# A change to a kernel

A Trainium2 kernel in raw Bass. Each change is traced through the code before it is run; then its result is given, and at the end why.

## The inputs

From the reference program:

~~~python
D_MODEL = 1024
BATCH = 1
SEQ = 256
DEPTH = 1
MEM_LEN = 256
ROPE_THETA = 500000.0
EPS = 1e-6
NEG = -1e30
Q_BLOCK = 128
N_BRANCH = 3
BRANCH_WIDTH = 512
A_HEADS = 8
A_HEAD_DIM = 64
A_ROT = A_HEAD_DIM // 4
IDX_HEADS = 8
IDX_DIM = 64
IDX_ROT = IDX_DIM // 4
TOPK_MAX = 256
B_HEADS = 8
B_NOPE = 64
B_ROPE = 32
B_VDIM = 64
B_QK = B_NOPE + B_ROPE
B_Q_RANK = 384
B_KV_RANK = 256
M_HEADS = 4
M_HEAD_DIM = 128
SPLITS = (
    A_HEADS * A_HEAD_DIM,
    A_HEADS * A_HEAD_DIM,
    A_HEADS * A_HEAD_DIM,
    IDX_HEADS * IDX_DIM,
    IDX_DIM,
    IDX_HEADS,
    BRANCH_WIDTH,
    B_Q_RANK,
    B_KV_RANK,
    B_ROPE,
    BRANCH_WIDTH,
    M_HEADS * M_HEAD_DIM,
    BRANCH_WIDTH,
    N_BRANCH * D_MODEL,
)
D_IN = (4 * A_HEADS * A_HEAD_DIM + IDX_DIM + IDX_HEADS + BRANCH_WIDTH
        + B_Q_RANK + B_KV_RANK + B_ROPE + BRANCH_WIDTH
        + M_HEADS * M_HEAD_DIM + BRANCH_WIDTH + N_BRANCH * D_MODEL)
CHUNK = 64
DA_HEADS = 4
DA_QK_DIM = D_MODEL // 16
def setup_inputs(seed=0):
    out = dict(first_inputs(seed))
    for name, value in second_inputs(seed + 1).items():
        if name != "x":
            out[name + "_2"] = value
    return out
def setup_inputs(seed=0):
    import zlib
    import numpy as np
    out = dict(_drawn_inputs(seed))
    spreads = {}
    factors = {'g_qn_a': 4.446,
     'g_kn_a': 7.616,
     'g_cq': 5.809,
     'g_ckv': 5.054,
     'g_qn_b': 5.232,
     'g_kn_b': 5.168,
     'g_mem': 8.0,
     'g_qn_m': 6.777,
     'g_kn_m': 7.871,
     'da_out_norm_2': 2.77,
     'norm_cross_2': 8.0,
     'norm_mem_2': 4.029,
     'cross_q_norm_2': 8.0,
     'cross_k_norm_2': 5.317,
     'b_group_2': 28.64,
     'b_expert_2': 29.377,
     'gla_out_norm_2': 4.15,
     'norm_ffn_2': 8.0}
    for name, (base, spread) in spreads.items():
        noise = np.random.default_rng([zlib.crc32(name.encode()), seed]).standard_normal(out[name].shape)
        drawn = base * np.exp(spread * noise) if base else spread * noise
        out[name] = __import__('jax').numpy.asarray(drawn.astype(out[name].dtype))
    for name, factor in factors.items():
        out[name] = (out[name] * factor).astype(out[name].dtype)
    return out
~~~

## The kernel

This version passes the check below. Parts that the changes do not touch are left out, as marked.

~~~python
import math
from contextlib import ExitStack
import numpy as np
import concourse.bass as bass
from concourse import mybir
F32 = mybir.dt.float32
I32 = mybir.dt.int32
BF16 = mybir.dt.bfloat16
U32 = mybir.dt.uint32
ALU = mybir.AluOpType
ACT = mybir.ActivationFunctionType
AX_X = mybir.AxisListType.X
P = 128
D = 1024
S = 256
TT = S // P
KD = D // P
# ... lines 18 to 29 left out
GROUPS = N_EXPERTS // GROUP
# ... lines 31 to 33 left out
RING = 4
STREAM = 10
IN_QA, IN_KI, IN_ZA, IN_CQ, IN_CKV, IN_ZB, IN_QM, IN_ZM, IN_GATES = 0, 2048, 2120, 2632, 3016, 3304, 3816, 4328, 4840
PJ_QA, PJ_KA, PJ_VA, PJ_QI, PJ_KI, PJ_WI, PJ_CKV, PJ_KR, PJ_CQ, PJ_QM, PJ_W = 0, 512, 1024, 1536, 2048, 2112, 2120, 2376, 2408, 2792, 3304
GC_NORM, GC_MEM, GC_MIX, GC_CROSS, GC_MEM2, GC_CQ, GC_CKV, GC_GATEB, GC_FFN, GC_N = 0, 8, 16, 24, 32, 40, 43, 45, 47, 55
GB_A, GB_B, GB_M, GB_DA, GB_DAO, GB_GLAO, GB_X, GB_ROUTE, GB_LAM, GB_N = 0, 128, 320, 576, 704, 832, 960, 1472, 1508, 1764
def two_block_layer(nc, A, out):
    ctx = ExitStack()
    with ctx:
        def sb(name, cols, dt=F32, parts=P):
            return ctx.enter_context(nc.sbuf_tensor(name, [parts, cols], dt))
        def sem(name):
            return ctx.enter_context(nc.semaphore(name))
# ... lines 47 to 56 left out
        XT = BIG2[:, 3328:5376]
        R1 = sb("R1", TT * D)
        R2 = sb("R2", KD * S)
        R4 = sb("R4", 1536)
        R5 = sb("R5", 4096)
# ... lines 62 to 66 left out
        before = sb("before", P, BF16)
# ... lines 68 to 84 left out
        SM, EX = SME[:, 0:1024], SME[:, 1024:2048]
# ... lines 86 to 90 left out
        RS = sb("RS", 32)
        SMALL = sb("SMALL", 80)
# ... lines 93 to 100 left out
        XT3, R2T = kt(XT[:, :], KD), kt(R2[:, :], KD)
        PJ3 = PJ[:, 0:TT * PJ_W].rearrange("p (t n) -> p t n", t=TT)
        QB = R4[:, :].rearrange("p (t n) -> p t n", t=TT)
        KB = R2[:, 0:1536].rearrange("p (t h d) -> p t h d", t=TT, h=8)
# ... lines 105 to 120 left out
        LZ, LA, LG_, LSUM = (T[:, i * 512:(i + 1) * 512] for T in (SM, EX) for i in range(2))
# ... lines 122 to 127 left out
        TH = [R3[:, h * 1024:(h + 1) * 1024] for h in range(2)]
# ... lines 129 to 143 left out
        R_den, R_full = rt(492, TT), rt(494, 1)
        R_gate, R_over = rt(496, TT, 32), rt(560, TT, 32)
        SELH = rt(624, TT, 16).bitcast(BF16)
        R_rs = SMALL[:, 76:78]
        M_xt = kt(R1[:, 0:1024], KD)
# ... lines 149 to 154 stand in the diff
        AUX = [ctx.enter_context(nc.psum_tensor(f"AUX{i}", [P, 512], F32)) for i in range(4)]
        SB0, TB, OB = 0, 2, 3
        slot_landed = [sem(f"slot_landed{i}") for i in range(RING)]
        gains_landed = sem("gains_landed")
        small_landed = sem("small_landed")
# ... lines 160 to 181 left out
        kb_joined = sem("kb_joined")
        pads_cleared = sem("pads_cleared")
        relu_used = sem("relu_used")
        masked = sem("masked")
        exped = sem("exped")
# ... lines 187 to 192 stand in the diff
        decay_e = sem("decay_e")
        gla_products = sem("gla_products")
        gla_padded = sem("gla_padded")
        mix_ready = sem("mix_ready")
        router_scaled = sem("router_scaled")
# ... lines 198 to 242 left out
        chunks = [
# ... lines 244 to 280 left out
        for h in range(2):
            chunks.append((f"wcq{h}", 512, [(0, cols(A["w_cq_2"][0], h * 512, h * 512 + 512))]))
        for h in range(2):
            chunks.append((f"wco{h}", 512, [(0, cols(A["w_co_2"][0], h * 512, h * 512 + 512))]))
        chunk_at = {name: c for c, (name, _, _) in enumerate(chunks)}
        landed_value, seen = [], [0] * RING
        for c, (_, _, parts) in enumerate(chunks):
            seen[c % RING] += 16 * len(parts)
            landed_value.append(seen[c % RING])
        def slot_of(name):
            c = chunk_at[name]
            width = chunks[c][1]
            k = SLOT // width
            return slots[c % RING][:, 0:k * width].rearrange("p (k n) -> p k n", k=k)
        acc_no, aux_no, aux_uses, last_job = {}, {}, [0] * 4, {}
        def wait_full(eng, key):
            if key in acc_no:
                n = acc_no[key]
                eng.wait_ge(acc_full[n % 2], n // 2 + 1)
                return ACC[n % 2]
# ... lines 301 to 306 stand in the diff
                eng.wait_ge(acc_free[n % 2], n // 2 + 1)
            else:
                b, n = aux_no[key]
                eng.wait_ge(aux_free[b], n + 1)
        def free_sem(key):
            return acc_free[acc_no[key] % 2] if key in acc_no else aux_free[aux_no[key][0]]
        units = {
            "A": [(t, h) for h in range(4) for t in range(TT)],
            "B": [(t, h) for h in range(4) for t in range(TT)],
            "M": [(None, h) for h in range(4)],
# ... lines 317 to 319 left out
        scales = {"A": 64 ** -0.5, "B": 96 ** -0.5, "M": 128 ** -0.5, "DA": 64 ** -0.5, "C": 256 ** -0.5}
        first_unit, n_units = {}, 0
        for name in ("A", "B", "M", "DA", "C"):
            first_unit[name] = n_units
            n_units += len(units[name])
# ... lines 325 to 376 left out
        def _(pe):
            def acc(key):
                n = len(acc_no)
                acc_no[key] = n
                if n >= 2:
                    pe.wait_ge(acc_free[n % 2], n // 2)
                return ACC[n % 2], acc_full[n % 2]
# ... lines 384 to 390 left out
            def wait_chunk(name):
                c = chunk_at[name]
                pe.wait_ge(slot_landed[c % RING], landed_value[c])
# ... lines 394 to 415 left out
            def project_t(name, rhs, tiles=4, m=P, after=None, k=KD, a=0, key=None):
                wait_chunk(name)
                bank, full = acc(key or name)
                w = slot_of(name)
                for j in range(tiles):
                    for i in range(k):
                        mm = nc.tensor.matmul(bank[0:m, j * S:(j + 1) * S], w[:, i, a + j * P:a + j * P + m],
                                              rhs[:, i, :], start=(i == 0), stop=(i == k - 1))
                        if (j, i) == (tiles - 1, k - 1):
                            mm.then_inc(full, 1)
                        if after:
                            after(j * k + i + 1, tiles * k)
                last_job[name] = key or name
# ... lines 429 to 462 left out
            def attend(name, a=0, b=None):
                score, value, dims = branches[name]
                U = len(units[name])
                for s in range(a, U + 3 if b is None else b):
# ... lines 467 to 487 left out
                    if s >= 3:
                        u = first_unit[name] + s - 3
                        t, h = units[name][s - 3]
                        nk = keys_of(t)
                        wait_drained(pe, ("T", u))
                        bank, full = aux(OB, ("O", u))
                        p = buf(PT, u)
                        for d in range(dims):
                            for j in range(nk // P):
                                first, last = j == 0, j == nk // P - 1
                                if name == "DA":
                                    mm = nc.tensor.matmul(bank[:, 0:P], p[:, j * P:(j + 1) * P], value(j, h, d),
                                                          start=first, stop=last)
                                elif name in ("A", "B"):
                                    for i in range(2):
                                        mm = nc.tensor.matmul(bank[64 * i:64 * i + 64, i * P:(i + 1) * P],
                                                              value(j, h, d)[:, 64 * i:64 * i + 64],
                                                              p[:, j * 256 + i * P:j * 256 + (i + 1) * P],
                                                              start=first, stop=last)
                                else:
# ... lines 508 to 513 stand in the diff
                    if done == begin + 1:
                        for key in ready:
                            wait_drained(pe, key)
                    upto = a + (b - a) * max(done - begin, 0) // (total - begin)
                    while at[0] < upto:
                        attend(name, at[0], at[0] + 1)
                        at[0] += 1
                return after
# ... lines 522 to 529 left out
            branches = {
                "A": (padded_score, lambda j, h, d: PJ3[:, j, PJ_VA + P * h:PJ_VA + P * h + P], 1),
                "B": (plain_score(lambda t, h, i: QBT[0:96, 2 * h + i, t * P:(t + 1) * P],
# ... lines 533 to 584 left out
            project("ka", XT3)
            project("va", XT3)
            project_t("za", XT3)
# ... lines 588 to 592 left out
            project_t("zb", XT3, after=spread("A", 0, 11, begin=7, ready=tiles + ["va"]))
            project("qm", XT3)
            pe.wait_ge(roped, 2)
            for t in range(TT):
                for g in range(2):
                    turn(g, ("qb", t, g))
# ... lines 599 to 625 stand in the diff
            pe.wait_ge(mem2_landed, 16)
            for t in range(TT):
                for g in range(2):
                    turn(2 * t + g, ("mem2", t, g))
            def merged_half(i):
# ... lines 631 to 636 left out
            project("ckv0", R2T, after=lambda done, total: turn_rows("x1", 1) if done == total - 3 else None)
            wait_turned("x1")
            project_t("gr", XT3, tiles=1, m=16)
            project_t("gqk", XT3)
            wait_drained(pe, "gr")
            bank, full = acc("gate_z")
            for h in range(2):
                mm = nc.tensor.matmul(bank[:, h * S:(h + 1) * S], GW[:, h * P:(h + 1) * P], GRT[:, :],
# ... lines 645 to 737 left out
            def start_sum(t, last):
                wait_drained(pe, last)
# ... lines 740 to 800 left out
            for head in range(4):
                if head < 3:
                    attend("C", 4 + head, 5 + head)
                wait_drained(pe, ("O", first_unit["C"] + head))
# ... lines 805 to 837 left out
            def expert_rows(bank, g, kind, done):
# ... lines 839 to 845 left out
                mm.then_inc(done, 1)
            for g in range(GROUPS):
# ... lines 848 to 877 left out
                for h in range(2):
                    pe.wait_ge(moe_out[h], g + 1)
                    for t in range(TT):
                        last = g == GROUPS - 1
# ... lines 882 to 887 left out
            with pe.If(fullest > CAP):
# ... lines 889 to 897 left out
                with pe.Fori(0, N_EXPERTS) as e:
                    for s in range(3):
                        pe.wait_ge(all_landed[s], e * 16 + 16)
                    for t in range(TT):
# ... lines 902 to 913 left out
                        for k in range(4):
                            for h in range(2):
                                mm = nc.tensor.matmul(ACC[t][:, h * 512:(h + 1) * 512], M_hidt[:, k, :],
# ... lines 917 to 920 left out
        def _(sp):
            sp.dma_start(R1v, rows(A["mem"])).then_inc(mem_landed, 16)
            for dst, src in gains:
                sp.dma_start(dst, src).then_inc(gains_landed, 16)
            sp.dma_start(pos_i[:, :], A["positions"][0].rearrange("(t p) -> p t", p=P),
# ... lines 926 to 932 stand in the diff
                    if c == 0:
                        sp.dma_start(dst[:, 0:4, :], src[:, 0:4, :]).then_inc(first_landed, 16)
                        dst, src = dst[:, 4:KD, :], src[:, 4:KD, :]
                    sp.dma_start(dst, src).then_inc(slot_landed[c % RING], 16)
                if c == 0:
                    sp.dma_start(X3, rows(A["x"])).then_inc(x_landed, 16)
                if c == RING - 1:
# ... lines 940 to 946 stand in the diff
            for name, a, b in (("w_group_2", 32, 36), ("w_expert_2", 0, 32)):
                sp.dma_start(kt(WR, KD)[:, :, a:b], A[name][0].rearrange("(k p) n -> p k n", p=P)).then_inc(router_landed, 16)
            for g in range(GROUPS):
                for kind, w in enumerate((WG, WU, WD)):
                    for e in range(GROUP):
                        n = load_no(g, kind, e)
                        if n in (2, 3):
                            wait_full(sp, last_job[f"wcq{n - 2}"])
                        elif n == 4:
                            wait_full(sp, ("S", first_unit["C"] + 3))
                            wait_full(sp, ("T", first_unit["C"] + 3))
                        elif n in (6, 7):
                            sp.wait_ge(x3_done, n - 4)
                        elif n == 9:
                            wait_full(sp, ("x3", 1, 1))
                            sp.wait_ge(rows_scaled, 2)
                        elif n >= STREAM:
                            before_g, before_kind = (n - STREAM) // GROUP // 3, (n - STREAM) // GROUP % 3
                            sp.wait_ge((moe_gate, moe_up, moe_down[1])[before_kind], before_g + 1)
                        if (g, kind) != (GROUPS - 1, 2):
                            sp.dma_start(stream[n % STREAM], w[g * GROUP + e].rearrange("(p k) n -> p (k n)", p=P)).then_inc(
# ... lines 968 to 974 left out
            sp.wait_ge(flag_ready, 1)
            fullest = sp.value_load(FLAG[0:1, 0:1])
            with sp.If(fullest > CAP):
                sp.wait_ge(moe_down[1], GROUPS)
                for w, dst, landed in ((WG, all_gates[0], 0), (WU, all_gates[1], 1), (WD, all_down, 2)):
                    sp.dma_start(dst, w[0].rearrange("(p k) n -> p k n", p=P)).then_inc(all_landed[landed], 16)
                with sp.Fori(1, N_EXPERTS) as e:
                    srcs = [w[bass.ds(e, 1), :, :].rearrange("e (p k) n -> p (e k) n", p=P) for w in (WG, WU, WD)]
                    sp.wait_ge(all_gate, e * 2)
                    sp.dma_start(all_gates[0], srcs[0]).then_inc(all_landed[0], 16)
                    sp.dma_start(all_gates[1], srcs[1]).then_inc(all_landed[1], 16)
                    sp.wait_ge(all_added, e * 2)
                    sp.dma_start(all_down, srcs[2]).then_inc(all_landed[2], 16)
            for h in range(2):
                for t in range(TT):
                    sp.wait_ge(out_ready[t], h + 1)
                    sp.dma_start(out[0, t * P:(t + 1) * P, h * 512:(h + 1) * 512],
                                 OUT[:, t, h * 512:(h + 1) * 512]).then_inc(stored, 16)
            sp.wait_ge(stored, 32 * TT)
        @block.gpsimd
        def _(pool):
            steps = [0]
            def link(ins):
                steps[0] += 1
                ins.then_inc(pool_steps, 1)
                pool.wait_ge(pool_steps, steps[0])
# ... lines 1001 to 1044 left out
            for t in range(TT):
                for i in range(2):
                    last = g.tensor_copy(EX[:, t * P + 64 * i:t * P + 64 * i + 64], PJ3[:, t, PJ_KI:PJ_KI + 64])
            last.then_inc(roped, 1)
            wait_drained(pool, "ukv0")
            wait_drained(pool, "ukv1")
            for t in range(TT):
                g.tensor_copy(KB[:, t, :, 0:64], KNB[:, t, :, :])
                last = g.tensor_copy(KB[:, t, :, 64:96],
                                     PJ3[:, t, PJ_KR:PJ_KR + 32].unsqueeze(1).broadcast_to([P, 8, 32]))
            last.then_inc(kb_joined, 1)
            pool.wait_ge(heads_normed, 3)
            for t in range(TT):
                rope(heads(QB, t, 0, 8, 96), t, 64, 16, 1, 8)
                rope(KB[:, t, :, :], t, 64, 16, 1, 8)
            g.memset(SMALL[:, 72:73], 0.0).then_inc(roped, 1)
            pool.wait_ge(heads_normed, 4)
# ... lines 1062 to 1067 stand in the diff
            g.memset(ATT, 0.0)
            link(g.memset(causal[:, 128:256], 0.0))
            g.memset(causal[0:64, 192:256], NEG).then_inc(pads_cleared, 1)
            wait_full(pool, ("x1", 1, 1))
            wait_full(pool, ("x1", 1, 0))
            g.memset(ZT[:, :], 0.0).then_inc(pads_cleared, 1)
# ... lines 1074 to 1087 left out
        def _(act):
            a_ = nc.scalar
            steps = [0]
            def link(ins):
                steps[0] += 1
                ins.then_inc(act_steps, 1)
                act.wait_ge(act_steps, steps[0])
            def square_rows(n, src, junk, ready, tiles=range(TT)):
                for r in ready:
                    wait_drained(act, r) if r in acc_no else act.wait_ge(*r)
                for t in tiles:
                    last = a_.activation(junk[:, t, :], src[:, t, :], ACT.Square, scale=D ** -0.5,
                                         accum_out=SMALL[:, 64 + t:65 + t])
                last.then_inc(rows_squared, 1)
            sq_calls = [0]
            def square_heads(src, dst, w):
# ... lines 1104 to 1106 left out
                a_.activation(dst, src, ACT.Square, scale=w ** -0.5).then_inc(squares_ready, 1)
            def drain(key, pairs):
                bank = wait_full(act, key)
                for dst, src in pairs:
                    last = a_.activation(dst, src(bank), ACT.Copy)
                last.then_inc(free_sem(key), 1)
            def by_token(T3, c, width=512):
                return [(T3[:, t, c:c + width], lambda b, t=t: b[:, t * 512:t * 512 + width]) for t in range(TT)]
            def drain_turned(key, dst, n, rows_=P):
                t = key[1]
                drain(key, [(dst[0:rows_, :, t * P:(t + 1) * P],
                             lambda b: b[0:rows_, 0:n * P].rearrange("p (k q) -> p k q", k=n))])
            def drain_padded(key, dst):
# ... lines 1120 to 1123 left out
            def soften(name, a=0, b=None):
                U = len(units[name])
                for s in range(a, U + 2 if b is None else b):
                    if s < U:
# ... lines 1128 to 1131 left out
                        for i in range(2):
                            last = a_.activation(e[:, i, :], e[:, i, :], ACT.Exp, bias=stat(u, 0)[:, i:i + 1],
                                                 accum_out=stat(u, 1)[:, i:i + 1])
                        last.then_inc(exped, 1)
                    if s >= 2:
# ... lines 1137 to 1140 left out
                        if u >= 2:
                            wait_full(act, ("O", u - 2))
                        a_.activation(buf(PT, u)[:, 0:n], bank[:, 0:n], ACT.Copy).then_inc(free_sem(("T", u)), 1)
# ... lines 1144 to 1148 left out
            a_.activation(trig[:, 128:192], trig[:, 64:128], ACT.Sin).then_inc(trig_ready, 1)
            def drain_mem(key, c):
                bank = wait_full(act, key)
                for t in range(TT):
                    last = a_.activation(R1v[:, t, c:c + 512], bank[:, t * 512:(t + 1) * 512], ACT.Copy,
                                         scale=SMALL[:, 74 + t:75 + t])
                last.then_inc(free_sem(key), 1)
# ... lines 1156 to 1164 left out
            for t in range(TT):
                for j, (c, w) in enumerate(((PJ_CQ, 384), (PJ_CKV, 256))):
                    junk = ((SM[:, 0:384], SM[:, 384:640]), (SM[:, 640:1024], EX[:, 768:1024]))[t][j]
                    last = a_.activation(junk, PJ3[:, t, c:c + w], ACT.Square, scale=w ** -0.5,
                                         accum_out=SMALL[:, 68 + 2 * t + j:69 + 2 * t + j])
            last.then_inc(rows_squared, 1)
# ... lines 1171 to 1186 left out
            for n in range(8):
# ... lines 1188 to 1191 left out
                a_.activation(buf(SM, n)[:, 0:2 * nk], bank[:, 0:2 * nk], ACT.Relu).then_inc(free_sem(("dots", n)), 1)
# ... lines 1193 to 1197 left out
            def tanh_of(key, dst, cols_=lambda b: b[:, :], done=None):
                bank = wait_full(act, key)
                a_.activation(dst, cols_(bank), ACT.Tanh, scale=0.5).then_inc(done or tanh_ready, 1)
            tanh_of("za", ZT[:, 0:1024])
# ... lines 1202 to 1205 left out
            tanh_of("zb", ZT[:, 1024:2048])
# ... lines 1207 to 1209 left out
            for t in range(TT):
                for h in range(2):
                    drain_turned(("qb", t, h), QBT[:, 4 * h:4 * h + 4, :], 4, 96)
                    drain_turned(("kb", t, h), KBT[:, 4 * h:4 * h + 4, :], 4, 96)
            soften("B")
            tanh_of("zm", ZT[:, 2048:3072])
            for t in range(TT):
# ... lines 1217 to 1232 stand in the diff
            act.wait_ge(mem2_scaled, 1)
            square_rows(3, X3, ZTv, ["wout0", "wout1"])
            def drain_mem2(key, T3, c):
                bank = wait_full(act, key)
                for t in range(TT):
                    last = a_.activation(T3[:, t, c:c + 512], bank[:, t * 512:(t + 1) * 512], ACT.Copy,
                                         scale=SMALL[:, 78 + t:79 + t])
                last.then_inc(free_sem(key), 1)
            drain_mem2("ckv0", R1v, 0)
            drain("gr", [(GRT[:, :], lambda b: b[0:16, 0:S])])
            bank = wait_full(act, "gqk")
            a_.activation(GQ, bank[:, 0:512], ACT.Copy, scale=64 ** -0.5)
            a_.activation(GK, bank[:, 512:1024], ACT.Copy).then_inc(free_sem("gqk"), 1)
            bank = wait_full(act, "gate_z")
            for h in range(2):
                last = a_.activation(LZ[:, h * S:(h + 1) * S], bank[:, h * S:(h + 1) * S], ACT.Identity,
                                     bias=GC[:, GC_GATEB + h:GC_GATEB + h + 1])
            last.then_inc(free_sem("gate_z"), 1)
# ... lines 1251 to 1253 left out
            a_.activation(LA, LA, ACT.Ln, bias=1.0).then_inc(decay_a, 1)
# ... lines 1255 to 1262 left out
            a_.activation(EL, LSUM, ACT.Exp).then_inc(decay_e, 1)
# ... lines 1264 to 1271 left out
            a_.activation(SMALL[:, 50:52], SMALL[:, 48:50], ACT.Exp).then_inc(lambda_exp, 1)
# ... lines 1273 to 1285 left out
            for k in range(2):
                wait_drained(act, ("O", first_unit["C"] - 1 - k))
            square_heads(MIXA, SQ[:, 0:1024].rearrange("p (t n) -> p t n", t=TT), 128)
            for h in (1, 0):
                for t in range(TT):
                    drain_turned(("mix", t, h), XT3[:, 4 * h:4 * h + 4, :], 4)
# ... lines 1292 to 1311 left out
            def square_x3(t, h):
                act.wait_ge(rows_out, 2 * t + h + 1)
                a_.activation(ZTv[:, t, h * 512:(h + 1) * 512], X3[:, t, h * 512:(h + 1) * 512], ACT.Square,
                              scale=D ** -0.5, accum_out=SMALL[:, 64 + 2 * t + h:65 + 2 * t + h]).then_inc(x3_squared, 1)
            def scale_rows(t):
                act.wait_ge(x3_scale, t + 1)
                a_.activation(ZTv[:, t, :].rearrange("q (k p) -> q k p", k=KD), X3[:, t, :].rearrange("q (p k) -> q k p", k=KD),
                              ACT.Copy, scale=R_rs[:, t:t + 1]).then_inc(rows_scaled, 1)
# ... lines 1320 to 1330 left out
            a_.activation(R_exp, R_dif, ACT.Exp).then_inc(route_exp, 1)
            for g in range(GROUPS):
                act.wait_ge(moe_gate, g + 1)
                a_.activation(M_gated, AUX[2][:, :], ACT.Tanh, scale=0.5).then_inc(moe_tanh, 1)
                act.wait_ge(moe_picks_turned, g + 1)
                a_.activation(M_place, AUX[3][:, 0:256], ACT.Copy).then_inc(moe_picks_t, 1)
# ... lines 1337 to 1339 left out
                for h in range(2 if g < GROUPS - 1 else 1):
                    act.wait_ge(moe_down[h], g + 1)
                    a_.activation(M_o[:, h * 512:(h + 1) * 512], AUX[2 + h][:, :], ACT.Copy).then_inc(moe_out[h], 1)
            with act.If(fullest > CAP):
                with act.Fori(0, N_EXPERTS * TT) as u:
                    act.wait_ge(all_gate, u + 1)
                    a_.activation(M_gated, AUX[0][:, :], ACT.Tanh, scale=0.5).then_inc(all_tanh, 1)
# ... lines 1347 to 1352 left out
        def _(dve):
            v = nc.vector
            steps = [0]
            def link(ins):
                steps[0] += 1
                ins.then_inc(dve_steps, 1)
                dve.wait_ge(dve_steps, steps[0])
            def rsqrt(n, src, out=None):
# ... lines 1361 to 1368 left out
                for k in range(3):
# ... lines 1370 to 1374 left out
                    dst = y if k < 2 else RS[:, 0:n] if out is None else out
# ... lines 1376 to 1431 left out
                ins.then_inc(free_sem(("S", u)), 1)
                wait_drained(dve, ("S", u))
                v.tensor_reduce(stat(u, 0), m, AX_X, ALU.max, negate=True).then_inc(masked, 1)
            def normalize(name, u, t, h):
# ... lines 1436 to 1439 left out
                if name == "DA":
                    link(v.tensor_scalar(e[:, 0, :], e[:, 0, :], stat(u, 2)[:, 0:1], None, ALU.mult))
                    link(v.tensor_scalar(stat(u, 2)[:, 1:2], stat(u, 2)[:, 1:2], SMALL[:, 54:55], None, ALU.mult))
                    v.scalar_tensor_tensor(out=e[:, 0, :], in0=e[:, 1, :], scalar=stat(u, 2)[:, 1:2], in1=e[:, 0, :],
                                           op0=ALU.mult, op1=ALU.add).then_inc(normed, 1)
                else:
                    v.tensor_tensor(e, e, stat(u, 2).unsqueeze(2).broadcast_to([P, 2, nk]), ALU.mult).then_inc(normed, 1)
            def take_output(name, u, t, h):
                bank = wait_full(dve, ("O", u))
                free = free_sem(("O", u))
# ... lines 1450 to 1460 left out
                ins.then_inc(free, 1)
            def attention(name, a=0, b=None):
                U = len(units[name])
                for s in range(a, U + 3 if b is None else b):
                    for lag, step in ((0, mask_scores), (1, normalize), (3, take_output)):
                        if 0 <= s - lag < U:
                            step(name, first_unit[name] + s - lag, *units[name][s - lag])
            tanhs = [0]
            def silu_t(key, dst):
# ... lines 1470 to 1472 left out
                v.scalar_tensor_tensor(out=dst, in0=dst, scalar=1.0, in1=bank[:, :], op0=ALU.add,
                                       op1=ALU.mult).then_inc(free_sem(key), 1)
            dve.wait_ge(consts_ready, 1)
            bank = wait_full(dve, "gains")
            v.tensor_copy(GC[:, :], bank[:, 0:GC_N]).then_inc(free_sem("gains"), 1)
# ... lines 1478 to 1500 left out
            drain_rows("x0", XT3, GC_NORM)
# ... lines 1502 to 1517 left out
            for t in range(TT):
                for name, n, dst, gain in (("cq", 3, CQT, GC_CQ), ("ckv", 2, CKVT, GC_CKV)):
                    bank = wait_full(dve, (name, t))
                    v.tensor_tensor(dst[:, :, t * P:(t + 1) * P], bank[:, 0:n * P].rearrange("p (k q) -> p k q", k=n),
                                    GC[:, gain:gain + n].unsqueeze(2).broadcast_to([P, n, P]),
                                    ALU.mult).then_inc(free_sem((name, t)), 1)
# ... lines 1524 to 1589 left out
            norm_heads(SQ[:, :], 32, 64, apply_a(lambda t: hv(PJ3[:, t, 0:1024], 16), None, GB_A), 2)
            silu_t("za", ZT[:, 0:1024])
            attention("A")
            silu_t("zb", ZT[:, 1024:2048])
            norm_heads(SQ[:, 0:1024], 8, 128,
# ... lines 1595 to 1607 stand in the diff
                    ins.then_inc(free_sem(key), 1)
                    if n:
                        wait_drained(dve, key)
                        ins = v.tensor_tensor(dst, dst, tmp, ALU.add)
                        if n == 2:
# ... lines 1613 to 1616 left out
            def add_to_x(key, h, factor):
                bank = wait_full(dve, key)
                x = X3[:, :, h * 512:(h + 1) * 512]
                v.scalar_tensor_tensor(out=x, in0=bank[:, :].rearrange("p (t n) -> p t n", t=TT), scalar=factor, in1=x,
                                       op0=ALU.mult, op1=ALU.add).then_inc(free_sem(key), 1)
# ... lines 1622 to 1628 left out
            drain_rows("x1", XT3, GC_MIX)
            lam = GB[:, GB_LAM:GB_LAM + 256].rearrange("p (a b d) -> p a b d", a=2, b=2)
            link(v.tensor_tensor(lam[:, :, 0, :], lam[:, :, 0, :], lam[:, :, 1, :], ALU.mult))
            v.tensor_reduce(SMALL[:, 48:50], lam[:, :, 0, :], AX_X, ALU.add).then_inc(lambda_dots, 1)
# ... lines 1633 to 1642 left out
            v.tensor_tensor(chunked_(LE), ls[:, :, 63:64].broadcast_to([P, 8, CHUNK]), ls, ALU.subtract).then_inc(decay_a, 1)
# ... lines 1644 to 1653 left out
            for t in range(TT):
# ... lines 1655 to 1657 left out
                v.copy_predicated(ATT[:, t, :, :], future[:, :].bitcast(U32).unsqueeze(1).broadcast_to([P, 4, P]),
                                  pb[:, 1]).then_inc(free_sem(("intra", t)), 1)
# ... lines 1660 to 1662 left out
            v.tensor_copy(KEN[64:128, 1, :, :], kb_[64:128]).then_inc(free_sem("kend"), 1)
            dve.wait_ge(tanh_ready, 4)
            bank = wait_full(dve, "gg")
            v.scalar_tensor_tensor(out=GG, in0=GG, scalar=1.0, in1=bank[:, :].rearrange("p (t n) -> p t n", t=TT),
                                   op0=ALU.add, op1=ALU.mult).then_inc(free_sem("gg"), 1)
            for c in range(3):
# ... lines 1669 to 1678 left out
                ins.then_inc(free_sem(("state", c)), 1)
# ... lines 1680 to 1708 left out
            def add_tile(key, t):
                bank = wait_full(dve, (key, t))
                v.tensor_tensor(X3[:, t, :], bank[:, :], X3[:, t, :], ALU.add).then_inc(free_sem((key, t)), 1)
                wait_drained(dve, (key, t))
            for t in range(TT):
                add_tile("wo", t)
                norm_tile(t, X3, ZTv, 6 + t)
                drain_rows("x2", XT3, GC_CROSS, [t])
# ... lines 1717 to 1721 left out
            def take_x3(t, h):
                dve.wait_ge(x3_done, 1 + t + (t and h))
                v.tensor_copy(X3[:, t, h * 512:(h + 1) * 512], ACC[t][:, h * 512:(h + 1) * 512]).then_inc(rows_out, 1)
            def scale_of(t):
# ... lines 1726 to 1728 left out
                v.tensor_tensor(SMALL[:, c:c + 1], SMALL[:, c:c + 1], SMALL[:, c + 1:c + 2], ALU.add).then_inc(x3_summed, 1)
# ... lines 1730 to 1732 left out
            def route(t):
                bank = wait_full(dve, ("router", t))
                v.scalar_tensor_tensor(out=R_log[:, t, 0:36], in0=bank[:, 0:36], scalar=R_rs[:, t:t + 1],
                                       in1=GB[:, GB_ROUTE:GB_ROUTE + 36], op0=ALU.mult,
                                       op1=ALU.add).then_inc(free_sem(("router", t)), 1)
# ... lines 1738 to 1747 left out
            def rank(t):
                dve.wait_ge(route_ready, t + 1)
                bank = wait_full(dve, ("ranks", t))
                v.scalar_tensor_tensor(out=R_rank[:, t, :], in0=bank[:, 0:32], scalar=1.0, in1=SELH[:, t, :], op0=ALU.add,
                                       op1=ALU.mult).then_inc(free_sem(("ranks", t)), 1)
# ... lines 1753 to 1867 left out
~~~

## The check

Each version is built for the chip and then run in the instruction-level simulator with its race detector on. The run must end, and the outputs must be finite and agree with the reference within bounds. A version can fail by a data race, a semaphore race, a deadlock, NaN or inf, wrong values, a read of memory that it has not written, or a refusal by the build. The simulator fills memory that was never written with NaN and refuses most reads of bytes that still belong to an earlier tile.

## Change 1, to the kernel above

~~~diff
--- before.py
+++ after.py
@@ -149,6 +149,9 @@
         M_o, M_gated, M_hid = R2[:, 0:1024], R2[:, 1024:1536], R2[:, 1536:2048]
         M_hidt, M_place = kt(R3[:, 0:512], 4), R3[:, 512:768]
         M_pick, M_gpick = (R3[:, 768 + i * 256:1024 + i * 256].rearrange("p (t n) -> p t n", t=TT) for i in range(2))
+        gate_chunks = [f"gate{n}{h}" for n in range(3) for h in range(2)]
+        T_x = R2[:, :].rearrange("p (i k q) -> p i k q", i=4, k=4)
+        S_a, S_b = (R5[:, 2048 + 1024 * i:3072 + 1024 * i].rearrange("p (k n) -> p k n", k=4) for i in range(2))
         spare = [R5[:, :], SQE[:, :], BIG2[:, 1280:5376], BIG1[:, 2048:6144]]
         OUT = v2(R1)
         ACC = [ctx.enter_context(nc.psum_tensor(f"ACC{i}", [P, 1024], F32)) for i in range(2)]
@@ -187,6 +190,11 @@
         normed = sem("normed")
         tanh_ready = sem("tanh_ready")
         merged_ready = sem("merged_ready")
+        x_sums = sem("x_sums")
+        w_sums = sem("w_sums")
+        block_products = sem("block_products")
+        gate_sums = sem("gate_sums")
+        gate_tanh = sem("gate_tanh")
         lambda_dots = sem("lambda_dots")
         lambda_exp = sem("lambda_exp")
         decay_a = sem("decay_a")
@@ -301,6 +309,11 @@
             b, n = aux_no[key]
             eng.wait_ge(aux_full[b], n + 1)
             return AUX[b]
+        def wait_chunk_used(eng, job):
+            if isinstance(job, int):
+                eng.wait_ge(block_products, 4 * job + 4)
+            else:
+                wait_full(eng, job)
         def wait_drained(eng, key):
             if key in acc_no:
                 n = acc_no[key]
@@ -508,6 +521,36 @@
                                     mm = nc.tensor.matmul(bank[:, d * 256:(d + 1) * 256], value(j, h, d),
                                                           p[:, j * 256:(j + 1) * 256], start=first, stop=last)
                         mm.then_inc(full, 1)
+            def x_block(i, j):
+                return XT3[:, 4 * i:4 * i + 4, j * P:(j + 1) * P]
+            def project_blocks(name, after=None):
+                c = gate_chunks.index(name)
+                wait_chunk(name)
+                w = slot_of(name)
+                def w_block(i, j):
+                    return w[:, 4 * j:4 * j + 4, 256 * i:256 * i + 256]
+                if c == 0:
+                    pe.wait_ge(x_sums, 4)
+                low, low_full = acc((name, "low"))
+                products = [(w_block(0, 0), x_block(0, 0), None, False), (w_block(0, 1), x_block(1, 0), None, True),
+                            (S_a, T_x[:, 0], 1, False), (S_b, T_x[:, 1], 3, True),
+                            (w_block(1, 0), T_x[:, 2], 3, False), (w_block(1, 1), T_x[:, 3], None, True),
+                            (S_b, x_block(1, 1), 4, True)]
+                for m, (left, right, sums, last) in enumerate(products):
+                    if m == 4:
+                        high, high_full = acc((name, "high"))
+                    bank = (low if m < 4 else high)[:, 256 * (m % 4):256 * (m % 4) + 256]
+                    if sums:
+                        pe.wait_ge(w_sums, 4 * c + sums)
+                    for j in range(2):
+                        for k in range(4):
+                            mm = nc.tensor.matmul(bank[:, j * P:(j + 1) * P], left[:, k, j * P:(j + 1) * P], right[:, k, :],
+                                                  start=(k == 0), stop=(k == 3))
+                            if last and (j, k) == (1, 3):
+                                mm.then_inc(block_products, 1)
+                            if after:
+                                after(m * 8 + j * 4 + k + 1)
+                last_job[name] = c
             def spread(name, a, b, begin=0, ready=()):
                 at = [a]
                 def after(done, total):
@@ -599,27 +642,30 @@
                     turn(2 + g, ("kb", t, g))
             tiles = [(name, t, g) for t in range(TT) for g in range(2) for name in ("qb", "kb")]
             project_t("zm", XT3, after=spread("B", 0, 11, begin=5, ready=tiles))
-            def start_m(done, total):
+            def start_m(done):
                 if done == 2:
                     pe.wait_ge(heads_normed, 5)
                     for t in range(TT):
                         turn(t, ("qm", t))
                         turn(2 + t, ("km", t))
-                if done == 12:
+                if done == 14:
                     for t in range(TT):
                         wait_drained(pe, ("qm", t))
                         wait_drained(pe, ("km", t))
                     wait_drained(pe, "mv")
-                m_part(done, total)
-            m_part = spread("M", 0, 4, begin=12)
-            project_t("gate00", XT3, after=start_m)
-            project_t("gate01", XT3, after=spread("M", 4, 7))
+                if done in (14, 22, 30, 38):
+                    attend("M", (done - 14) // 8, (done - 14) // 8 + 1)
+            def end_m(done):
+                if done in (6, 18, 30):
+                    attend("M", 4 + (done - 6) // 12, 5 + (done - 6) // 12)
+            project_blocks("gate00", start_m)
+            project_blocks("gate01", end_m)
             wait_drained(pe, ("O", first_unit["A"] + 7))
             for h in range(2):
                 project_t("wb0", YT[:, 0:4, :], k=4, a=512 * h, key=f"wb0{h}")
             for n in (1, 2):
-                project_t(f"gate{n}0", XT3)
-                project_t(f"gate{n}1", XT3)
+                project_blocks(f"gate{n}0")
+                project_blocks(f"gate{n}1")
                 wait_drained(pe, ("O", first_unit["ABM"[n]] + len(units["ABM"[n]]) - 1))
                 for h in range(2):
                     project_t(f"wb{n}", YT[:, 4 * n:4 * n + 4, :], k=4, a=512 * h, key=f"wb{n}{h}")
@@ -926,7 +972,7 @@
                          allow_slow_non_contiguous=True).then_inc(pos_landed, 16)
             for c, (name, width, parts) in enumerate(chunks):
                 if c >= RING:
-                    wait_full(sp, last_job[chunks[c - RING][0]])
+                    wait_chunk_used(sp, last_job[chunks[c - RING][0]])
                 for first, src in parts:
                     k, n = src.shape[1], src.shape[2]
                     dst = slot_of(name)[:, 0:k, first:first + n]
@@ -940,7 +986,7 @@
                     for dst, src in small:
                         sp.dma_start(dst, src).then_inc(small_landed, 16)
                 if name == "wout0":
-                    wait_full(sp, "gate21")
+                    wait_chunk_used(sp, last_job["gate21"])
                     sp.dma_start(v2(XT), rows(A["mem_2"])).then_inc(mem2_landed, 16)
             wait_full(sp, ("mix", 1, 1))
             wait_full(sp, ("mix", 1, 0))
@@ -1062,6 +1108,33 @@
             for t in range(TT):
                 rope(heads(PJ3, t, PJ_QA, 16, 64), t, 0, 8, 2, 16)
             g.memset(SMALL[:, 73:74], 0.0).then_inc(roped, 1)
+            def add(out, a, b, op, counter, value):
+                g.tensor_tensor(out, a, b, op).then_inc(counter, 1)
+                pool.wait_ge(counter, value)
+            for t in range(TT):
+                for h in range(2):
+                    wait_full(pool, ("kb", t, h))
+            xb = [[XT3[:, 4 * i:4 * i + 4, j * P:(j + 1) * P] for j in range(2)] for i in range(2)]
+            add(T_x[:, 0], xb[0][1], xb[0][0], ALU.subtract, x_sums, 1)
+            add(T_x[:, 1], xb[1][1], T_x[:, 0], ALU.subtract, x_sums, 2)
+            add(T_x[:, 2], xb[1][1], xb[0][1], ALU.subtract, x_sums, 3)
+            add(T_x[:, 3], T_x[:, 1], xb[1][0], ALU.subtract, x_sums, 4)
+            for k in range(2):
+                wait_full(pool, ("S", first_unit["B"] + len(units["B"]) - 1 - k))
+            for c, name in enumerate(gate_chunks):
+                pool.wait_ge(slot_landed[chunk_at[name] % RING], landed_value[chunk_at[name]])
+                w = slot_of(name)
+                w11, w12, w21, w22 = (w[:, 4 * j:4 * j + 4, 256 * i:256 * i + 256] for i in range(2) for j in range(2))
+                if c:
+                    pool.wait_ge(block_products, 4 * c - 2)
+                add(S_a, w21, w22, ALU.add, w_sums, 4 * c + 1)
+                add(w21, w11, w21, ALU.subtract, w_sums, 4 * c + 2)
+                if c:
+                    pool.wait_ge(block_products, 4 * c)
+                add(S_b, S_a, w11, ALU.subtract, w_sums, 4 * c + 3)
+                pool.wait_ge(block_products, 4 * c + 2)
+                add(S_b, w12, S_b, ALU.subtract, w_sums, 4 * c + 4)
+            pool.wait_ge(block_products, 4 * len(gate_chunks))
             for k in range(2):
                 wait_full(pool, ("O", first_unit["M"] + 2 + k))
             g.memset(QPAD, 0.0).then_inc(pads_cleared, 1)
@@ -1217,16 +1290,14 @@
                 drain_turned(("qm", t), QMT, 4)
                 drain_turned(("km", t), KMT, 4)
             by_half = lambda b: b[:, :].rearrange("p (t n) -> p t n", t=TT)
-            whole = lambda b: b[:, :]
+            def tanh_gate(c):
+                wait_drained(act, (gate_chunks[c], "high"))
+                a_.activation(TH[c % 2], TH[c % 2], ACT.Tanh, scale=0.5).then_inc(gate_tanh, 1)
             soften("M", 0, 4)
-            tanh_of("gate00", TH[0], whole, free_sem("gate00"))
+            tanh_gate(0)
             soften("M", 4)
-            wait_drained(act, ("O", first_unit["M"] - 1))
-            tanh_of("gate01", TH[1], whole, free_sem("gate01"))
-            for n in (1, 2):
-                for h in range(2):
-                    wait_drained(act, f"wb{n - 1}{h}")
-                    tanh_of(f"gate{n}{h}", TH[h], whole, free_sem(f"gate{n}{h}"))
+            for c in range(1, 6):
+                tanh_gate(c)
             wait_drained(act, "wb21")
             act.wait_ge(rows_squared, 3)
             square_rows(2, v2(XT), R3v, [(mem2_landed, 16)])
@@ -1595,13 +1666,46 @@
                        lambda: apply_heads(lambda t: (hv(PJ3[:, t, PJ_QM:PJ_QM + 512], 4), 4 * t), GB_M), 1)
             attention("B")
             silu_t("zm", ZT[:, 2048:3072])
-            attention("M")
+            def gate_blocks(c):
+                low, high = (ACC[acc_no[gate_chunks[c], part] % 2] for part in ("low", "high"))
+                m1, m2, m5, m6 = (low[:, 256 * i:256 * i + 256].rearrange("p (j q) -> p j q", j=2) for i in range(4))
+                m7, m4, m3 = (high[:, 256 * i:256 * i + 256].rearrange("p (j q) -> p j q", j=2) for i in range(3))
+                out = TH[c % 2].rearrange("p (i j t q) -> p i j t q", i=2, j=2, t=TT)
+                o11, o12, o21, o22 = (out[:, i, :, t, :] for i in range(2) for t in range(TT))
+                done = [5 * c]
+                def add(dst, a, b, op=ALU.add, free=None):
+                    if free:
+                        v.tensor_tensor(dst, a, b, op).then_inc(free_sem(free), 1)
+                        wait_drained(dve, free)
+                    else:
+                        done[0] += 1
+                        v.tensor_tensor(dst, a, b, op).then_inc(gate_sums, 1)
+                        dve.wait_ge(gate_sums, done[0])
+                dve.wait_ge(block_products, 4 * c + 1)
+                link(v.tensor_copy(o21, m1))
+                add(o11, m2, o21)
+                dve.wait_ge(block_products, 4 * c + 2)
+                add(o21, m6, o21)
+                add(o12, m5, o21)
+                dve.wait_ge(block_products, 4 * c + 3)
+                add(o22, m7, o21)
+                add(o21, o22, m4, ALU.subtract)
+                add(o22, m5, o22, free=(gate_chunks[c], "low"))
+                dve.wait_ge(block_products, 4 * c + 4)
+                add(o12, m3, o12, free=(gate_chunks[c], "high"))
+            attention("M", 0, 4)
+            gate_blocks(0)
+            attention("M", 4)
+            gate_blocks(1)
             for n in range(3):
+                for h in range(2):
+                    if n:
+                        gate_blocks(2 * n + h)
                 for h in range(2):
                     dst = R1[:, h * 1024:(h + 1) * 1024]
                     tmp = R4[:, 0:1024]
                     key = f"wb{n}{h}"
-                    wait_drained(dve, f"gate{n}{h}")
+                    dve.wait_ge(gate_tanh, 2 * n + h + 1)
                     bank = wait_full(dve, key)
                     ins = v.scalar_tensor_tensor(out=dst if n == 0 else tmp, in0=TH[h], scalar=1.0, in1=bank[:, :],
                                                  op0=ALU.add, op1=ALU.mult)
~~~

### Trace

1. The hunks in order.
 - Names: `gate_chunks`, `T_x` over all of R2, `S_a`/`S_b` over R5 columns 2048 to 4095.
 - Five new semaphores: `x_sums`, `w_sums`, `block_products`, `gate_sums`, `gate_tanh`.
 - `wait_chunk_used`, which takes an int job or a key.
 - PE: `project_blocks`, seven half-size products per gate chunk into two ACC banks keyed "low" and "high".
 - PE: `start_m`/`end_m` respaced; gate jobs moved from `project_t` to `project_blocks`.
 - SP: slot reuse and the `mem_2` load wait through `wait_chunk_used`.
 - Pool: sums of x and w blocks before the QPAD memset.
 - ACT: `tanh_gate` in place on TH.
 - DVE: `gate_blocks` reads ACC, writes TH; the merge loop waits on `gate_tanh`.

2. Shapes. `T_x` is 4 x 4 x 128 = 2048 columns, and R2 has `KD * S` = 2048. `S_a` and `S_b` are 4 x 256 = 1024 each, ending at 4096, the width of R5. `w_block(i, j)` takes k rows 4j to 4j+3 and 256 output features. All fit, with no new allocation except semaphores.

3. Is the algebra right? With A as the transposed weights, Pool forms `S_a` = A21+A22, w21 := A11-A21, `S_b` = S1-A11, then `S_b` = A12-S2. The x side is T1 = B12-B11, T2 = B22-T1, T3 = B22-B12, T4 = T2-B21. The products are A11·B11, A12·B21, S1·T1, S2·T2, S3·T3, A22·T4 and S4·B22. DVE makes o11 = m2+m1, o21 = m6+m1, o12 = m5+o21, o22 = m7+o21, o21 = o22-m4, o22 += m5, o12 += m3. These are the Winograd sums. The TH layout (i j t q) equals the old column order j*256 + token. The values would be right.

4. Pool ordering against PE. `w_sums` values are 4c+1 to 4c+4. Product 2 waits for 4c+1, product 3 for 4c+3 and product 4 (the rewritten w21) for 4c+3, which follows 4c+2. Product 6 waits for 4c+4. For c = 1 Pool rewrites `S_a` after `block_products` >= 2, when chunk 0's product 3 is done and so product 2 is too. It rewrites `S_b` after >= 4. The second `S_b` write waits for 4c+2, after product 3 has read S2. In-place w21 is read only by product 4. Each Pool sum is followed by a wait on its own completion. Each of these closes on its printed wait.

5. PSUM. An ACC tensor is 1024 fp32, two banks. DVE starts on low columns 0 to 511 at 4c+1 while PE writes 512 to 1023. At 4c+2 it takes the other bank while PE writes high, and at 4c+3 it takes high's first bank while product 6 goes to column 512. PE and DVE never share a bank. Each `start` group ends before the next one in its bank starts, so the Trainium skill's PSUM rule that `first_mm` clears bits over a whole bank and not data leaves finished products intact. Every DVE add has one PSUM input, as that page requires.

6. R2 reuse. KB is R2[:, 0:1536], read by the "kb" turns. Pool waits `wait_full(pool, ("kb", t, h))` for all four before writing `T_x`. For R5, Pool waits for the last two B score jobs. What else lies in columns 2048 and up is in left-out lines, so nothing is concluded there.

7. M interleaving. At gate00 the PE runs attend steps 0 to 3 at counts 14, 22, 30, 38, and DVE runs `attention("M", 0, 4)` before `gate_blocks(0)`. The "high" bank is claimed at m = 4 and needs only "zm" drained, which DVE does before M. At gate01, steps 4 to 6 come at 6, 18, 30. Low waits for gate00 low to be freed by `gate_blocks(0)`, which depends on nothing later. No cycle there.

8. The ACC counters. `acc` does `n = len(acc_no)`, stores the key and returns `ACC[n % 2], acc_full[n % 2]`. `wait_full` later demands `eng.wait_ge(acc_full[n % 2], n // 2 + 1)`. The scheme needs every acc job to increment its full semaphore exactly once. `project_t` does so with `mm.then_inc(full, 1)`. In `project_blocks`:
 `low, low_full = acc((name, "low"))`
 `high, high_full = acc((name, "high"))`
 and the only increment is `mm.then_inc(block_products, 1)`. Are `low_full` or `high_full` used elsewhere? The hunk header adds 30 lines, and all 30 are printed; neither name appears again. `gate_blocks` and the Pool code increment only `gate_sums`, `dve_steps`, the free semaphores, `x_sums` and `w_sums`. So each gate chunk takes one number of each parity and leaves both acc_full counts one short.

9. With numbers: let gate00 low be n = N, N even for the example. Then high is N+1, gate01 has N+2 and N+3, wb00 is N+4 and wb01 is N+5. Before gate00, `acc_full[0]` has reached N/2. The gates add nothing. wb00 adds one, giving N/2 + 1. DVE, after `dve.wait_ge(gate_tanh, 1)`, runs `wait_full(dve, "wb00")`, which asks for (N+4)/2 + 1 = N/2 + 3. It is short by 2. An odd N gives the same shortage, since both parities lose 2.

10. Could later jobs make up the 2? The PE's next acc is gate10 low, number N+6. It waits `acc_free[0]` >= (N+6)/2, which needs wb00's drain. Frees do stay in step: `gate_blocks` increments both keys' free semaphores, so the free count stands at (N+4)/2 when wb00 is filled. The missing drain is the one DVE performs only after its blocked wait. PE is therefore stuck at gate10, and no further acc_full increment can be issued on that parity. Pool waits for chunk 2's `block_products`, and ACT for `(gate_chunks[2], "high")` to drain. Every one of them stands behind PE or DVE.

11. Does DVE reach that wait? `gate_blocks(0)` and `gate_blocks(1)` wait on `block_products`, which is incremented properly. `gate_tanh` reaches 1 after `wait_drained(act, (gate_chunks[0], "high"))`, which DVE's last add satisfies. PE reaches wb00 because gate01 low is freed. The stall occurs at wb00.

12. SP: `wait_chunk_used` takes the int path for gate chunks, 4c+4, which is right. For other jobs it uses `wait_full` on acc keys, so reuse of a wb slot would meet the same shortage, but that changes nothing about the first stall.

13. Weighing: the arithmetic, PSUM banks and Pool ordering close. The acc_full shortage is certain on every schedule, since counts and not timing decide it. The unseen contents of upper R5 and R3 remain only possible faults. The forecast is that DVE waits for ever for wb00's full count while PE waits for its drain: a deadlock.

Verdict before the run: it deadlocks (chance of passing: 4 in 100).

### Result

The version deadlocked.

~~~text
DeadlockException: Deadlock detected!
simulate(): machine quiescent with 46 timeline(s) still parked — deadlock:
  core 0 I-3482: parked on SemWait { wait: SyncWait { sync_type: semaphore, id: 114, ant_name: Some("acc_full1"), wait_mode: sem_ge_imm, wait_value: Some(11), wait_reg: None }, receive_overhead_ns: 0 }
  core 0 I-3926: parked on SemWait { wait: SyncWait { sync_type: semaphore, id: 146, ant_name: Some("block_products"), wait_mode: sem_ge_imm, wait_value: Some(10), wait_reg: None }, receive_overhead_ns: 35 }
  core 0 I-4260: parked on SemWait { wait: SyncWait { sync_type: semaphore, id: 116, ant_name: Some("acc_free1"), wait_mode: sem_ge_imm, wait_value: Some(12), wait_reg: None }, receive_overhead_ns: 8 }
  core 0 I-5272: parked on SemWait { wait: SyncWait { sync_type: semaphore, id: 113, ant_name: Some("acc_full0"), wait_mode: sem_ge_imm, wait_value: Some(11), wait_reg: None }, receive_overhead_ns: 7 }
  core 0 I-984: parked on SemWait { wait: SyncWait { sync_type: semaphore, id: 115, ant_name: Some("acc_free0"), wait_mode: sem_ge_imm, wait_value: Some(11), wait_reg: None }, receive_overhead_ns: 29 }
[cut]
~~~

## Trying a fix

Steps 8 to 10 found it. The cut message fits N = 16: "wb00" (20) wants `acc_full0` 11, "wb01" (21) `acc_full1` 11, "gate10" low (22) `acc_free0` 11, its high (23) `acc_free1` 12, and Pool `block_products` 10. Each unsignalled bank needs one full increment.

~~~diff
--- before.py
+++ after.py
@@ -547,4 +547,6 @@
                             mm = nc.tensor.matmul(bank[:, j * P:(j + 1) * P], left[:, k, j * P:(j + 1) * P], right[:, k, :],
                                                   start=(k == 0), stop=(k == 3))
+                            if m in (3, 6) and (j, k) == (0, 3):
+                                mm.then_inc(low_full if m == 3 else high_full, 1)
                             if last and (j, k) == (1, 3):
                                 mm.then_inc(block_products, 1)
~~~

Both counters gain one per gate chunk, so "wb00" and "wb01" meet their counts. The chosen matmuls carry no other increment, and PE order keeps the counts in sequence. `gate_blocks` still waits on `block_products`, so the full signal coming before the product's last half misleads no printed reader. The remaining risk is a fault after chunk 2, where the first run stopped, or in unseen uses of R2 and R5. Chance of passing: 86 in 100.

The patched version passed the check.

The run confirms that the missing full increments were the fault; it does not prove either increment alone, and the patched version was not run on a chip. The patch cures it and gives up no part of the change. The full counts come four matmuls early; low's could sit on product 4's first matmul. The forecast put the remaining risk after chunk 2, but PE stopped before chunk 2's first product, so chunk 2's own products were still untried. The parked `acc_free1` 12 is ACT's `wait_drained` in `tanh_gate(2)`, 23 // 2 + 1; PE's own claim of number 23 would ask for 11.

## Why change 1 failed

The deciding rule comes from the code's own counting: `wait_full` derives its value from the ACC number, `n // 2 + 1`, so every number drawn by `acc` owes one full increment. Before the change the gate jobs ran through `project_t`, whose `mm.then_inc(full, 1)` paid it. The waits can never be met, so a chip would hang too.

The trace in hindsight. The verdict before the run was right. Steps 8 to 10 decided it, and they hold. The message supplies N = 16 and agrees with steps 9 and 10. Step 12's SP shortage is the parked `acc_full1` wait; the patched version cures it with the same increments. Step 6 left open what else lies in the upper half of R5, in left-out lines. The deadlock does not settle that, but the patched version keeps `S_a` and `S_b` there and passed the check.

To carry over. When a new job draws numbers from a shared bank counter whose full waits are computed from those numbers, check that every number drawn increments its full semaphore once as well as its free semaphore, and work out the next ordinary job's wait.
